# A change to a kernel

A Trainium2 kernel in Tile. Each change is traced through the code before it is run; then its result is given, and at the end why.

## The reference

~~~python
import numpy as np
def setup_inputs():
    batch, seq, dim = 16, 512, 1024
    num_loras = 8
    return {
        "x": np.random.randn(batch, seq, dim).astype(np.float32),
        "router_weights": np.random.randn(dim, num_loras).astype(np.float32),
    }
def reference(x: np.ndarray, router_weights: np.ndarray) -> np.ndarray:
    logits = np.matmul(x, router_weights)
    exp_logits = np.exp(logits - np.max(logits, axis=-1, keepdims=True))
    return (exp_logits / np.sum(exp_logits, axis=-1, keepdims=True)).astype(np.float32)
import numpy as _np_drawn
_drawn = setup_inputs
def setup_inputs():
    _np_drawn.random.seed(160462276)
    return _drawn()
~~~

## The kernel

This version passes the check below.

~~~python
from contextlib import ExitStack
import concourse.bass as bass
import concourse.tile as tile
from concourse import bass_utils, mybir
from concourse.masks import make_identity
from concourse._compat import with_exitstack
@with_exitstack
def kernel_body(
    ctx: ExitStack,
    tc: tile.TileContext,
    x: bass.AP,
    router_weights: bass.AP,
    out: bass.AP,
):
    nc = tc.nc
    P = 128
    B, S, D = x.shape
    D2, N = router_weights.shape
    assert D2 == D
    M = B * S
    KO = D // P
    J = M // P
    x_rows = x.rearrange("b s d -> (b s) d").rearrange("(p j) d -> p j d", p=P)
    out_rows = out.rearrange("b s n -> (b s) n").rearrange("(p j) n -> p j n", p=P)
    fp32 = mybir.dt.float32
    bf16 = mybir.dt.bfloat16
    Exp = mybir.ActivationFunctionType.Exp
    X = mybir.AxisListType.X
    ALU = mybir.AluOpType
    LOADS = [1, 1, 2] + [4] * 14 + [2, 1, 1]
    GROUPS = [8] * 7 + [4, 2, 1, 1]
    assert sum(LOADS) == J and sum(GROUPS) == J
    STORES = {6: (0, 56), len(GROUPS) - 1: (56, J)}
    const = ctx.enter_context(tc.tile_pool(name="const", bufs=1))
    xpool = ctx.enter_context(tc.tile_pool(name="x", bufs=1))
    xtp = ctx.enter_context(tc.tile_pool(name="xT", bufs=4))
    sm = ctx.enter_context(tc.tile_pool(name="sm", bufs=2))
    psum_t = ctx.enter_context(tc.tile_pool(name="psum_t", bufs=4, space=bass.MemoryType.PSUM))
    psum_l = ctx.enter_context(tc.tile_pool(name="psum_l", bufs=3, space=bass.MemoryType.PSUM))
    x_of = []
    with tc.manual_schedule():
        identity = const.tile([P, P], bf16)
        w_f32 = const.tile([P, KO, N], fp32)
        w_bf = const.tile([P, KO, N], bf16)
        outv = const.tile([P, J, N], fp32)
        nc.sync.dma_start(
            out=w_f32[:],
            in_=router_weights.rearrange("(ko ki) n -> ki ko n", ki=P),
        )
        j0 = 0
        for i, r in enumerate(LOADS):
            xb = xpool.tile([P, r, D], bf16, name=f"x_{i}", tag=f"x_{i}")
            nc.gpsimd.dma_start(out=xb[:], in_=x_rows[:, j0:j0 + r, :])
            x_of += [(xb, k) for k in range(r)]
            j0 += r
            if i == 0:
                make_identity(nc, identity)
        nc.vector.tensor_copy(out=w_bf[:], in_=w_f32[:])
        group_of = [(g, k) for g, n in enumerate(GROUPS) for k in range(n)]
        first = [sum(GROUPS[:g]) for g in range(len(GROUPS))]
        logits = {}
        pend = None
        def project(j, xT):
            g, k = group_of[j]
            if k == 0:
                logits[g] = psum_l.tile([P, GROUPS[g], N], fp32, name="lg")
            for ko in range(KO):
                nc.tensor.matmul(
                    logits[g][:, k, :],
                    lhsT=xT[:, ko, :],
                    rhs=w_bf[:, ko, :],
                    start=(ko == 0),
                    stop=(ko == KO - 1),
                )
            if k == GROUPS[g] - 1:
                softmax(g)
        def softmax(g):
            n, a = GROUPS[g], first[g]
            lg = logits.pop(g)
            mx = sm.tile([P, n, 1], fp32, name="mx")
            nc.vector.reduce_max(mx[:, :, 0], lg[:], axis=X)
            ex = sm.tile([P, n, N], fp32, name="ex")
            nc.vector.tensor_tensor(
                out=ex[:], in0=lg[:], in1=mx[:].broadcast_to([P, n, N]), op=ALU.subtract
            )
            ev = sm.tile([P, n, N], fp32, name="ev")
            nc.scalar.activation(ev[:], ex[:], func=Exp)
            ssum = sm.tile([P, n, 1], fp32, name="ssum")
            nc.vector.reduce_sum(ssum[:, :, 0], ev[:], axis=X)
            inv = sm.tile([P, n, 1], fp32, name="inv")
            nc.vector.reciprocal(inv[:], ssum[:])
            nc.vector.tensor_tensor(
                out=outv[:, a:a + n, :], in0=ev[:], in1=inv[:].broadcast_to([P, n, N]), op=ALU.mult
            )
            if g in STORES:
                lo, hi = STORES[g]
                nc.sync.dma_start(out=out_rows[:, lo:hi, :], in_=outv[:, lo:hi, :])
        for j in range(J):
            xb, k = x_of[j]
            pt = psum_t.tile([P, KO, P], bf16, name="pt")
            for ko in range(KO):
                nc.tensor.transpose(pt[:, ko, :], xb[:, k, ko * P:(ko + 1) * P], identity[:])
            xT = xtp.tile([P, KO, P], bf16, name="xT")
            nc.vector.tensor_copy(out=xT[:], in_=pt[:])
            if pend is not None:
                project(*pend)
            pend = (j, xT)
        project(*pend)
_INS = ['x', 'router_weights']
_OUTS = [((16, 512, 8), 'float32')]
def kernel(**inputs):
    import numpy as _np
    import concourse.bacc as _bacc
    import concourse.tile as _tile
    from concourse import mybir as _mybir
    from concourse.bass_utils import run_bass_kernel_spmd as _run
    nc = _bacc.Bacc("TRN2", target_bir_lowering=False, num_devices=1)
    arrays, args = {}, []
    for name in _INS:
        a = _np.ascontiguousarray(inputs[name])
        if a.dtype.kind in "iu":
            a = a.astype(_np.int64)
        arrays[f"in_{name}_dram"] = a
        args.append(nc.dram_tensor(f"in_{name}_dram", a.shape, _mybir.dt.from_np(a.dtype), kind="ExternalInput").ap())
    for i, (shape, dtype) in enumerate(_OUTS):
        dt = _mybir.dt.from_np(_np.dtype(dtype))
        args.append(nc.dram_tensor(f"out_{i}_dram", shape, dt, kind="ExternalOutput").ap())
    with _tile.TileContext(nc) as tc:
        kernel_body(tc, *args)
    r = _run(nc, [arrays], core_ids=[0])
    got = tuple(r.results[0][f"out_{i}_dram"] for i in range(len(_OUTS)))
    return got[0]
~~~

## The check

Each version is built for the chip and then run in the instruction-level simulator with its race detector on. The run must end, and the outputs must be finite and agree with the reference within bounds. A version can fail by a data race, a semaphore race, a deadlock, NaN or inf, wrong values, a read of memory that it has not written, or a refusal by the build. The simulator fills memory that was never written with NaN and refuses most reads of bytes that still belong to an earlier tile. Tile gives a tile its slot at its first write; tiles of one tag take their slots in the order in which the code first writes them, while other ready work may be reordered; a deadlock over slots is found when the kernel is built.

## Change 1, to the kernel above

~~~diff
--- before.py
+++ after.py
@@ -1,8 +1,8 @@
+import copy
 from contextlib import ExitStack
 import concourse.bass as bass
 import concourse.tile as tile
 from concourse import bass_utils, mybir
-from concourse.masks import make_identity
 from concourse._compat import with_exitstack
 @with_exitstack
 def kernel_body(
@@ -27,85 +27,341 @@
     Exp = mybir.ActivationFunctionType.Exp
     X = mybir.AxisListType.X
     ALU = mybir.AluOpType
-    LOADS = [1, 1, 2] + [4] * 14 + [2, 1, 1]
-    GROUPS = [8] * 7 + [4, 2, 1, 1]
-    assert sum(LOADS) == J and sum(GROUPS) == J
-    STORES = {6: (0, 56), len(GROUPS) - 1: (56, J)}
-    const = ctx.enter_context(tc.tile_pool(name="const", bufs=1))
-    xpool = ctx.enter_context(tc.tile_pool(name="x", bufs=1))
-    xtp = ctx.enter_context(tc.tile_pool(name="xT", bufs=4))
-    sm = ctx.enter_context(tc.tile_pool(name="sm", bufs=2))
-    psum_t = ctx.enter_context(tc.tile_pool(name="psum_t", bufs=4, space=bass.MemoryType.PSUM))
-    psum_l = ctx.enter_context(tc.tile_pool(name="psum_l", bufs=3, space=bass.MemoryType.PSUM))
-    x_of = []
-    with tc.manual_schedule():
-        identity = const.tile([P, P], bf16)
-        w_f32 = const.tile([P, KO, N], fp32)
-        w_bf = const.tile([P, KO, N], bf16)
-        outv = const.tile([P, J, N], fp32)
-        nc.sync.dma_start(
-            out=w_f32[:],
-            in_=router_weights.rearrange("(ko ki) n -> ki ko n", ki=P),
-        )
-        j0 = 0
+    LOADS = [4] * 13 + [2, 2, 2] + [1] * 5
+    PIECES = [4, 2, 2]
+    G = 8
+    TRIPS = 29
+    LOOP_T = 2 * TRIPS
+    ALONE = 3
+    DONE = 56
+    assert sum(LOADS) == J - 1 and sum(PIECES) == KO
+    VN, SN = 5, 3
+    place = [16640]
+    def sb(name, shape, dtype):
+        size = mybir.dt.size(dtype)
+        for n in shape[1:]:
+            size *= n
+        at = place[0]
+        place[0] = -(-(at + size) // 64) * 64
+        return nc.alloc_sbuf_tensor_at(name, shape, dtype, offset=at).ap()
+    def ps(name, shape, dtype):
+        return nc.alloc_psum_tensor(name, shape, dtype).ap()
+    with tc.tile_critical():
+        X_AT = place[0]
+        xa = sb("x_all", [P, J, D], bf16)
+        x_f32 = sb("x_f32", [P, LOADS[0], D], fp32)
+        identity = sb("identity", [P, P], bf16)
+        ident = sb("ident", [P, P], fp32)
+        w8 = sb("w8", [KO, P, N], fp32)
+        w_bf = sb("w_bf", [P, KO, N], bf16)
+        outv = sb("outv", [P, J, N], fp32)
+        filler = sb("filler", [P, 512], bf16)
+        xTv = [sb(f"xTv{i}", [P, VN, P], bf16) for i in range(2)]
+        xTs = [sb(f"xTs{i}", [P, SN, P], bf16) for i in range(2)]
+        xTz = [sb(f"xTz{i}", [P, n, P], bf16) for i, n in enumerate(PIECES)]
+        mx = [sb(f"mx{i}", [P, G, 1], fp32) for i in range(2)]
+        ex = [sb(f"ex{i}", [P, G, N], fp32) for i in range(2)]
+        ev = [sb(f"ev{i}", [P, G, N], fp32) for i in range(2)]
+        ssum = [sb(f"ssum{i}", [P, G, 1], fp32) for i in range(2)]
+        inv = [sb(f"inv{i}", [P, G, 1], fp32) for i in range(2)]
+        low = sb("low", [P, ALONE], fp32)
+        ev3 = sb("ev3", [P, ALONE, N], fp32)
+        sum3 = sb("sum3", [P, ALONE, 1], fp32)
+        inv3 = sb("inv3", [P, ALONE, 1], fp32)
+        LG_AT = 0x2000000
+        lg = ps("lg", [P, 2, G, 64], fp32)
+        ptv = [ps(f"ptv{i}", [P, 8, P], bf16) for i in range(2)]
+        pts = [ps(f"pts{i}", [P, 8, P], bf16) for i in range(2)]
+        spare = ps("spare", [P, 512], fp32)
+        extra = ps("extra", [P, 8, 64], fp32)
+        sem = tc.alloc_semaphore
+        s_f = [sem(f"s_f{i}") for i in range(2)]
+        s_w = sem("s_w")
+        s_ld = [sem(f"s_ld{i}") for i in range(len(LOADS))]
+        s_z = [sem(f"s_z{i}") for i in range(len(PIECES))]
+        s_cast = sem("s_cast")
+        s_m = sem("s_m")
+        s_d = sem("s_d")
+        s_id = sem("s_id")
+        s_idb = sem("s_idb")
+        s_fill = sem("s_fill")
+        s_wt = sem("s_wt")
+        s_wb = sem("s_wb")
+        s_xr = sem("s_xr")
+        s_tv = sem("s_tv")
+        s_ts = sem("s_ts")
+        s_cv = [sem(f"s_cv{i}") for i in range(2)]
+        s_cs = [sem(f"s_cs{i}") for i in range(2)]
+        s_zt = [sem(f"s_zt{i}") for i in range(len(PIECES))]
+        s_zc = [sem(f"s_zc{i}") for i in range(len(PIECES))]
+        s_p = sem("s_p")
+        s_ex = sem("s_ex")
+        s_ev = sem("s_ev")
+        s_low = sem("s_low")
+        s_e3 = sem("s_e3")
+        s_out = sem("s_out")
+        s_st = [sem(f"s_st{i}") for i in range(2)]
+        first = [sum(LOADS[:i]) for i in range(len(LOADS))]
+        load_of = [i for i, r in enumerate(LOADS) for _ in range(r)]
+        cols = [sum(PIECES[:i]) for i in range(len(PIECES))]
+        sp = nc.sync
+        for i in range(2):
+            sp.dma_start(
+                out=x_f32[:, 2 * i:2 * i + 2, :], in_=x_rows[:, 2 * i:2 * i + 2, :]
+            ).then_inc(s_f[i], 16)
+        for k in range(LOADS[0]):
+            sp.wait_ge(s_cast, k + 1).then_inc(s_xr, 1)
+        for i in range(1, len(LOADS)):
+            n = min(LOADS[i], LOOP_T + 1 - first[i])
+            if n > 0:
+                sp.wait_ge(s_ld[i], 16).then_inc(s_xr, n)
+        sp.wait_ge(s_z[0], 16)
+        sp.wait_ge(s_out, DONE // G)
+        sp.dma_start(out=out_rows[:, 0:DONE, :], in_=outv[:, 0:DONE, :]).then_inc(s_st[0], 16)
+        sp.wait_ge(s_out, DONE // G + 2)
+        sp.dma_start(out=out_rows[:, DONE:J, :], in_=outv[:, DONE:J, :]).then_inc(s_st[1], 16)
+        for s in s_st:
+            sp.wait_ge(s, 16)
         for i, r in enumerate(LOADS):
-            xb = xpool.tile([P, r, D], bf16, name=f"x_{i}", tag=f"x_{i}")
-            nc.gpsimd.dma_start(out=xb[:], in_=x_rows[:, j0:j0 + r, :])
-            x_of += [(xb, k) for k in range(r)]
-            j0 += r
-            if i == 0:
-                make_identity(nc, identity)
-        nc.vector.tensor_copy(out=w_bf[:], in_=w_f32[:])
-        group_of = [(g, k) for g, n in enumerate(GROUPS) for k in range(n)]
-        first = [sum(GROUPS[:g]) for g in range(len(GROUPS))]
-        logits = {}
-        pend = None
-        def project(j, xT):
-            g, k = group_of[j]
-            if k == 0:
-                logits[g] = psum_l.tile([P, GROUPS[g], N], fp32, name="lg")
-            for ko in range(KO):
-                nc.tensor.matmul(
-                    logits[g][:, k, :],
-                    lhsT=xT[:, ko, :],
-                    rhs=w_bf[:, ko, :],
-                    start=(ko == 0),
-                    stop=(ko == KO - 1),
+            if i:
+                nc.gpsimd.dma_start(
+                    out=xa[:, first[i]:first[i] + r, :], in_=x_rows[:, first[i]:first[i] + r, :]
+                ).then_inc(s_ld[i], 16)
+            if i == 2:
+                nc.gpsimd.memset(ident, 0.0).then_inc(s_m, 1)
+                nc.gpsimd.wait_ge(s_m, 1)
+                nc.gpsimd.affine_select(
+                    out=ident, in_=ident, compare_op=ALU.not_equal, fill=1.0, base=0,
+                    pattern=[[-1, P]], channel_multiplier=1,
+                ).then_inc(s_id, 1)
+                nc.gpsimd.memset(filler, 0.5).then_inc(s_fill, 1)
+        for i, n in enumerate(PIECES):
+            c = slice(cols[i] * P, (cols[i] + n) * P)
+            nc.gpsimd.dma_start(out=xa[:, J - 1, c], in_=x_rows[:, J - 1, c]).then_inc(s_z[i], 16)
+        pe = nc.tensor
+        r_x = [pe.alloc_register(f"rx{c}") for c in range(KO)]
+        r_l = pe.alloc_register("rl")
+        for c, r in enumerate(r_x):
+            pe.reg_mov(r, X_AT + D * 2 + c * P * 2 + (P - 1) * 2)
+        pe.reg_mov(r_l, LG_AT)
+        def at(ap, like, r):
+            return mybir.RegisterAccessPattern(
+                ap=ap, dtype=like.dtype, memsetref=like.tensor.name + "_set",
+                regref=r.name, is_regloc_offset=False, reg_ap_offset=r.name,
+                const_ap_offset=0, const_sub_tensor_id=0,
+            )
+        def again(like, **k):
+            return pe.add_instruction(copy.replace(like, name=f"I-{nc.next_id()}", **k))
+        def turn_ap(b, c):
+            return (ptv if c < VN else pts)[b][:, c if c < VN else c - VN, :]
+        def chunk(b, c):
+            return xTv[b][:, c, :] if c < VN else xTs[b][:, c - VN, :]
+        def loop_turn(b):
+            for c in range(KO):
+                if c == 0:
+                    pe.wait_ge(s_xr, 1)
+                t = again(
+                    turn_like,
+                    ins=(turn_like.ins[0], at([[J * D, P], [1, P]], xa, r_x[c])),
+                    outs=(pe.lower_ap(turn_ap(b, c), opt=False),),
                 )
-            if k == GROUPS[g] - 1:
-                softmax(g)
-        def softmax(g):
-            n, a = GROUPS[g], first[g]
-            lg = logits.pop(g)
-            mx = sm.tile([P, n, 1], fp32, name="mx")
-            nc.vector.reduce_max(mx[:, :, 0], lg[:], axis=X)
-            ex = sm.tile([P, n, N], fp32, name="ex")
-            nc.vector.tensor_tensor(
-                out=ex[:], in0=lg[:], in1=mx[:].broadcast_to([P, n, N]), op=ALU.subtract
+                if c == 0:
+                    t.then_inc(s_xr, -1)
+                if c == VN - 1:
+                    t.then_inc(s_tv, 1)
+                if c == KO - 1:
+                    t.then_inc(s_ts, 1)
+            for c in range(KO):
+                pe.reg_add(r_x[c], r_x[c], D * 2)
+        def turn(j):
+            for c in range(KO):
+                t = pe.transpose(turn_ap(j % 2, c), xa[:, j, c * P:(c + 1) * P], identity)
+                if c == VN - 1:
+                    t.then_inc(s_tv, 1)
+                if c == KO - 1:
+                    t.then_inc(s_ts, 1)
+            return t
+        def multiply(b, dst):
+            for c in range(KO):
+                if c == 0:
+                    pe.wait_ge(s_cv[b], 1)
+                if c == VN:
+                    pe.wait_ge(s_cs[b], 1)
+                if dst is None:
+                    m = again(
+                        mult_like,
+                        ins=(
+                            pe.lower_ap(w_bf[:, c, :], opt=False),
+                            pe.lower_ap(chunk(b, c), opt=False, for_matmul_weights=True),
+                        ),
+                        outs=(at([[2 * G * 64, P], [1, N]], lg, r_l),),
+                        start_tensor_calc=(c == 0),
+                        stop_tensor_calc=(c == KO - 1),
+                    )
+                else:
+                    m = pe.matmul(
+                        dst, lhsT=chunk(b, c), rhs=w_bf[:, c, :],
+                        start=(c == 0), stop=(c == KO - 1),
+                    )
+                if c == 0:
+                    m.then_inc(s_cv[b], -1)
+                if c == VN:
+                    m.then_inc(s_cs[b], -1)
+                if c == KO - 1:
+                    m.then_inc(s_p, 1)
+            if dst is None:
+                pe.reg_add(r_l, r_l, 256)
+                pe.reg_alu(r_l, r_l, -4097, ALU.bitwise_and)
+        def fill():
+            return pe.matmul(spare, lhsT=filler[:, 0:P], rhs=filler, start=True, stop=True)
+        w_ps = extra[:, 0:N, 0:KO]
+        pe.wait_ge(s_id, 1)
+        pe.wait_ge(s_w, 16)
+        for n in range(N):
+            t = pe.transpose(w_ps[:, n, :], w8[:, :, n], ident[0:KO, 0:KO])
+        t.then_inc(s_wt, 1)
+        pe.wait_ge(s_fill, 1)
+        mult_like = fill().ins
+        pe.wait_ge(s_idb, 1)
+        pe.wait_ge(s_xr, 1).then_inc(s_xr, -1)
+        turn_like = pe.transpose(turn_ap(0, 0), xa[:, 0, 0:P], identity).ins
+        turn(0)
+        pe.wait_ge(s_wb, 1)
+        with pe.Fori(0, TRIPS):
+            loop_turn(1)
+            multiply(0, None)
+            fill()
+            loop_turn(0)
+            multiply(1, None)
+            fill()
+        def dst_of(j):
+            if j < J - ALONE:
+                return lg[:, (j // G) % 2, j % G, 0:N]
+            return (lg[:, 0, 0, 0:N], extra[:, 0, 0:N], lg[:, 1, G - 1, 0:N])[j - J + ALONE]
+        for j in range(LOOP_T, J - 2):
+            pe.wait_ge(s_ld[load_of[j + 1]], 16)
+            turn(j + 1)
+            multiply(j % 2, dst_of(j))
+        z_bank = [pts[1][:, 0:PIECES[0], :], ptv[1][:, 0:PIECES[1], :], ptv[0][:, 0:PIECES[2], :]]
+        Z_ORDER = (0, 1, 2)
+        def turn_piece(i):
+            pe.wait_ge(s_z[i], 16)
+            for c in range(PIECES[i]):
+                k = (cols[i] + c) * P
+                t = pe.transpose(z_bank[i][:, c, :], xa[:, J - 1, k:k + P], identity)
+            t.then_inc(s_zt[i], 1)
+        turn_piece(0)
+        turn_piece(1)
+        multiply((J - 2) % 2, dst_of(J - 2))
+        turn_piece(2)
+        todo = [(i, c) for i in Z_ORDER for c in range(PIECES[i])]
+        for k, (i, c) in enumerate(todo):
+            if c == 0:
+                pe.wait_ge(s_zc[i], 1)
+            m = pe.matmul(
+                dst_of(J - 1), lhsT=xTz[i][:, c, :], rhs=w_bf[:, cols[i] + c, :],
+                start=(k == 0), stop=(k == KO - 1),
             )
-            ev = sm.tile([P, n, N], fp32, name="ev")
-            nc.scalar.activation(ev[:], ex[:], func=Exp)
-            ssum = sm.tile([P, n, 1], fp32, name="ssum")
-            nc.vector.reduce_sum(ssum[:, :, 0], ev[:], axis=X)
-            inv = sm.tile([P, n, 1], fp32, name="inv")
-            nc.vector.reciprocal(inv[:], ssum[:])
-            nc.vector.tensor_tensor(
-                out=outv[:, a:a + n, :], in0=ev[:], in1=inv[:].broadcast_to([P, n, N]), op=ALU.mult
-            )
-            if g in STORES:
-                lo, hi = STORES[g]
-                nc.sync.dma_start(out=out_rows[:, lo:hi, :], in_=outv[:, lo:hi, :])
-        for j in range(J):
-            xb, k = x_of[j]
-            pt = psum_t.tile([P, KO, P], bf16, name="pt")
-            for ko in range(KO):
-                nc.tensor.transpose(pt[:, ko, :], xb[:, k, ko * P:(ko + 1) * P], identity[:])
-            xT = xtp.tile([P, KO, P], bf16, name="xT")
-            nc.vector.tensor_copy(out=xT[:], in_=pt[:])
-            if pend is not None:
-                project(*pend)
-            pend = (j, xT)
-        project(*pend)
+        m.then_inc(s_p, 1)
+        act = nc.scalar
+        act.dma_start(
+            out=w8, in_=router_weights.rearrange("(ko ki) n -> ko ki n", ko=KO)
+        ).then_inc(s_w, 16)
+        for k in range(LOADS[0]):
+            if k % 2 == 0:
+                act.wait_ge(s_f[k // 2], 16)
+            act.copy(xa[:, k, :], x_f32[:, k, :]).then_inc(s_cast, 1)
+        def power(g, n):
+            act.wait_ge(s_ex, g + 1)
+            act.activation(ev[g % 2][:, 0:n, :], ex[g % 2][:, 0:n, :], func=Exp).then_inc(s_ev, 1)
+        def power_alone(k):
+            act.wait_ge(s_low, k + 1)
+            act.activation(
+                ev3[:, k, :], dst_of(J - ALONE + k), func=Exp, bias=low[:, k:k + 1]
+            ).then_inc(s_e3, 1)
+        def act_copy(j):
+            act.wait_ge(s_ts, j + 1)
+            act.copy(xTs[j % 2], pts[j % 2][:, 0:SN, :]).then_inc(s_cs[j % 2], 1)
+        for j in range(J - 2):
+            act_copy(j)
+            if j >= G and j % G == 1:
+                power(j // G - 1, G)
+        power(DONE // G, J - ALONE - DONE)
+        power_alone(0)
+        act_copy(J - 2)
+        act.wait_ge(s_zt[0], 1)
+        act.copy(xTz[0], z_bank[0]).then_inc(s_zc[0], 1)
+        power_alone(1)
+        power_alone(2)
+        dve = nc.vector
+        dve.wait_ge(s_id, 1)
+        dve.tensor_copy(out=identity, in_=ident).then_inc(s_idb, 1)
+        dve.wait_ge(s_wt, 1)
+        dve.tensor_copy(out=w_bf, in_=w_ps.rearrange("p n ko -> p ko n")).then_inc(s_wb, 1)
+        def dve_copy(j):
+            dve.wait_ge(s_tv, j + 1)
+            dve.tensor_copy(out=xTv[j % 2], in_=ptv[j % 2][:, 0:VN, :]).then_inc(s_cv[j % 2], 1)
+        def group(g, n):
+            b = g % 2
+            rows = lg[:, b, 0:n, 0:N]
+            def peak():
+                dve.wait_ge(s_p, g * G + n)
+                dve.reduce_max(mx[b][:, 0:n, 0], rows, axis=X).then_inc(s_d, 1)
+            def diff():
+                dve.wait_ge(s_d, 3 * g + 1)
+                dve.tensor_tensor(
+                    out=ex[b][:, 0:n, :], in0=rows, in1=mx[b][:, 0:n, :].broadcast_to([P, n, N]),
+                    op=ALU.subtract,
+                ).then_inc(s_ex, 1)
+            def total():
+                dve.wait_ge(s_ev, g + 1)
+                dve.reduce_sum(ssum[b][:, 0:n, 0], ev[b][:, 0:n, :], axis=X).then_inc(s_d, 1)
+            def recip():
+                dve.wait_ge(s_d, 3 * g + 2)
+                dve.reciprocal(inv[b][:, 0:n, :], ssum[b][:, 0:n, :]).then_inc(s_d, 1)
+            def scale():
+                dve.wait_ge(s_d, 3 * g + 3)
+                dve.tensor_tensor(
+                    out=outv[:, g * G:g * G + n, :], in0=ev[b][:, 0:n, :],
+                    in1=inv[b][:, 0:n, :].broadcast_to([P, n, N]), op=ALU.mult,
+                ).then_inc(s_out, 1)
+            return [peak, diff, total, recip, scale]
+        def low_alone(k):
+            dve.wait_ge(s_p, J - ALONE + k + 1)
+            dve.reduce_max(
+                low[:, k:k + 1], dst_of(J - ALONE + k), axis=X, negate=True
+            ).then_inc(s_low, 1)
+        def dve_piece(i):
+            dve.wait_ge(s_zt[i], 1)
+            dve.tensor_copy(out=xTz[i], in_=z_bank[i]).then_inc(s_zc[i], 1)
+        later = []
+        for j in range(J - 2):
+            dve_copy(j)
+            if j >= G and j % G == 0:
+                later += group(j // G - 1, G)
+            if later:
+                later.pop(0)()
+        assert not later
+        later = group(DONE // G, J - ALONE - DONE)
+        later.pop(0)()
+        later.pop(0)()
+        low_alone(0)
+        dve_copy(J - 2)
+        later.pop(0)()
+        dve_piece(1)
+        dve_piece(2)
+        low_alone(1)
+        low_alone(2)
+        for f in later:
+            f()
+        dve.wait_ge(s_e3, ALONE)
+        dve.reduce_sum(sum3[:, :, 0], ev3, axis=X).then_inc(s_d, 1)
+        dve.wait_ge(s_d, 3 * (DONE // G + 1) + 1)
+        dve.reciprocal(inv3, sum3).then_inc(s_d, 1)
+        dve.wait_ge(s_d, 3 * (DONE // G + 1) + 2)
+        dve.tensor_tensor(
+            out=outv[:, J - ALONE:J, :], in0=ev3, in1=inv3.broadcast_to([P, ALONE, N]), op=ALU.mult
+        ).then_inc(s_out, 1)
 _INS = ['x', 'router_weights']
 _OUTS = [((16, 512, 8), 'float32')]
 def kernel(**inputs):
~~~

### Trace

1. Hunks. The first adds `import copy` and drops `make_identity`. The second replaces the body with a hand-synchronised program inside `tc.tile_critical()`: SBUF tensors at fixed offsets from 16640; PSUM `lg`, `ptv`, `pts`, `spare`, `extra`; semaphores for loads (`s_f`, `s_w`, `s_ld`, `s_z`), hand-offs (`s_xr`, `s_tv`, `s_ts`, `s_cv`, `s_cs`, `s_zt`, `s_zc`, `s_p`), softmax and stores; a TensorE loop `pe.Fori(0, TRIPS)` with register addresses `r_x`, `r_l`; tail code for rows 58 to 63.

2. Constants. `LOADS` sums to 52+6+5 = 63 = J-1, with 21 entries; `first` is 0,4,…,48,52,54,56,58,59,60,61,62. `PIECES` sums to 8.

3. Space per partition. `x_all` 131072, `x_f32` 16384, `identity` 256, `ident` 512, `w8` 4096, `w_bf` 128, `outv` 2048, `filler` 1024, `xTv` 2560, `xTs` 1536, `xTz` 2048, softmax tensors about 1700. The total ends near 180000, well under 224 KiB. PSUM: `lg` 4096 bytes is 2 banks; `ptv` 2, `pts` 2, `spare` 1, `extra` 1. Exactly 8. `LG_AT = 0x2000000` is the PSUM base, and `lg` is allocated first.

4. Setup. `ident` is written by `memset`, then `affine_select` behind `s_m`; TensorE and VectorE wait on `s_id`. The weight transposes are fp32 in and fp32 out into `w_ps[:, n, :]`, giving `w_ps[ki, n, ko]`, and the copy to `w_bf` waits on `s_wt`. `extra` is reused for row 62 only after `pe.wait_ge(s_wb, 1)`. The casting loads are on GpSimd, the plain ones on SP and ScalarE; all legal.

5. `s_xr` count. SP adds 1 for each of rows 0 to 3, then n per load: loads 1 to 12 give 48, loads 13 to 15 give 6, load 16 gives min(1, 59-58) = 1, later loads n ≤ 0. Total 59. TensorE takes 1 for row 0 and 2×29 = 58 in the loop. The counts match, and one sequencer issues the increments in row order. Does the wait see different increments? It is a token count taken by one consumer; the Trainium skill does not say how the simulator treats a decrement.

6. Registers. `r_x[c]` starts at row 1, chunk c, plus `(P - 1) * 2` bytes, with pattern `[[J * D, P], [1, P]]`. Each `loop_turn` adds 2048 bytes, so trip 0 reads rows 1 and 2, trip 28 rows 57 and 58. The extra 254 bytes point at the last element of the chunk, which fits a weight load that reads columns backwards; the lowering that decides this is not printed, so it stays open. `r_l` steps 256 bytes per row, one `lg` slot; row 8 is at 2048 (bank 1); after row 15 the value 4096 is masked by `-4097` back to 0. Row 57 lands in bank 1, slot 1, as `dst_of` expects.

7. Extra transpose. `turn_like` emits one transpose into `turn_ap(0, 0)`, and `turn(0)` rewrites it with the same data. The Trainium skill, in PSUM — Partial Sum Buffer, states that matmuls start and complete in program order, so the two writes are ordered.

8. Reuse of `ptv`/`pts`. TensorE order: turn 0, turn 1, multiply 0, turn 2, multiply 1. Turn 2 rewrites bank set 0 after multiply 0 has waited on `s_cv[0]` and `s_cs[0]`, which fire when both copies of row 0 complete. Closed for every j. VectorE reads `ptv`, ScalarE reads `pts`: different banks.

9. Reuse of `xTv`/`xTs`. `dve_copy(2)` waits `s_tv` ≥ 3, raised by turn 2, which follows all matmuls of multiply 0 that read `xTv[0]`. Same for `act_copy` and `s_ts`. Tokens: `s_cv[b]` is decremented by multiply j before turn j+2 permits the next increment, so it never passes 1.

10. Reuse of `lg`. Group 0 (bank 0): `peak` after `dve_copy(8)` waits `s_p` ≥ 8; `diff` follows `dve_copy(9)`. Meanwhile TensorE writes rows 8 to 15 into bank 1. Multiply 16 rewrites bank 0 after `s_cv[0]` from `dve_copy(16)`. Is `diff` complete by then? `dve_copy(16)` comes after `total`, which waited `s_ev` ≥ 1, raised by `power`, which waited on `s_ex` from `diff`. Ordered by semaphores. `s_d` gains 3 per group, matching 3g+1 to 3g+3. Group 6 pops at j = 56 to 60, so `later` is empty.

11. Softmax buffers. `power(g)` rewrites `ev[b]` behind `s_ex` of group g, whose `diff` is issued on VectorE after `scale` of g-2; `diff(g)` rewrites `ex[b]` after `total(g-2)` waited for that `power`. The `ev` case rests on VectorE's FIFO queue with many waited instructions between; `scale(g-2)` precedes `peak(g)` by more than eight rows.

12. Deadlock in the steady state. ScalarE runs `power(0)` after `act_copy(9)`; it needs `diff`, which needs `dve_copy(9)` (turn 9 done) and `s_p` ≥ 8. Neither needs `act_copy(10)`. No cycle.

13. Tail. The loop over j = 58 to 61 turns rows 59 to 62, waiting on loads 17 to 20. Row 61 goes to `lg` bank 0, last read by `diff` of group 6 at j = 57, and `dve_copy(61)` follows `total(6)`. Group 7 reads rows 56 to 60 in bank 1 after `s_p` ≥ 61. Row 62 goes to `extra`. Row 63 goes to bank 1, slot 7. Does that write collide with `diff(7)`? Its first matmul waits `s_zc[0]`, raised by the ScalarE copy that follows `power(7)`, which waited `s_ex` ≥ 8. Ordered.

14. Same-bank readers. `low_alone(k)` and `power_alone(k)` read one bank, ordered by `s_low`. `z_bank[0]` is `pts[1]` and `z_bank[1]` is `ptv[1]`, last copied for row 61; multiply 61 waited for both. `z_bank[2]` is `ptv[0]`, written after multiply 62 waited on `s_cv[0]` from `dve_copy(62)`. Each piece has one reader behind `s_zt[i]`.

15. Tail liveness. `low_alone(0)` needs `s_p` ≥ 62 (multiply 61, needing only copies of row 61). `power_alone(0)` then frees `act_copy(62)`; multiply 62 proceeds. `dve_piece(2)` needs multiply 62; `low_alone(2)` needs `s_p` = 64, which needs `s_zc[0..2]`, all raised earlier in their queues. `s_d` is 24 after group 7, then 25 and 26 match the final waits. `s_out` reaches 7 for rows 0 to 55 and 9 for the rest; both stores are waited.

16. Weighing. No count, bank or buffer check led to a certain fault. Open points: the 254-byte register offset of step 6, which would give wrong values or an out-of-range read if the read ran forwards, and the decrementing semaphores, which the detector could flag. Neither is shown faulty by printed lines. The riskiest traced access is the row 63 write into `lg` bank 1, closed by `pe.wait_ge(s_zc[i], 1)` behind `power(DONE // G, ...)`. The forecast is a pass, with moderate confidence.

Verdict before the run: it passes the check (chance of passing: 57 in 100).

### Result

The version failed with a semaphore race.

~~~text
SemaphoreRace: PE (I-212) waits for semaphore $135 s_xr >= 1 but is not ordered after PE (I-183) (decremented it to 0), which can make it false again: on hardware the wait may pass before that, after it, or never.
~~~

## Trying a fix

The message says that TensorE's wait `s_xr >= 1` (I-212) is not ordered after its own decrement I-183. Counting instructions, these are likely the wait of `loop_turn(0)` and the first transpose of `loop_turn(1)`. The new `t.then_inc(s_xr, -1)` fires when that transpose completes. Between them stand only waits for row 0's copies, which need turn 0 but not turn 1, so the next wait may take the old token. `m.then_inc(s_cv[b], -1)` repeats the slip: the waits before multiply j+2 prove turn j+1, issued before multiply j. A repair must spend each token in the wait itself, as the line before `turn_like` does. `s_cs[b]` can stay: a true `s_cv[b]` wait for row j+2 proves turn j+2, hence multiply j.

~~~diff
--- before.py
+++ after.py
@@ -160,5 +160,5 @@
             for c in range(KO):
                 if c == 0:
-                    pe.wait_ge(s_xr, 1)
+                    pe.wait_ge(s_xr, 1).then_inc(s_xr, -1)
                 t = again(
                     turn_like,
@@ -166,6 +166,4 @@
                     outs=(pe.lower_ap(turn_ap(b, c), opt=False),),
                 )
-                if c == 0:
-                    t.then_inc(s_xr, -1)
                 if c == VN - 1:
                     t.then_inc(s_tv, 1)
@@ -185,5 +183,5 @@
             for c in range(KO):
                 if c == 0:
-                    pe.wait_ge(s_cv[b], 1)
+                    pe.wait_ge(s_cv[b], 1).then_inc(s_cv[b], -1)
                 if c == VN:
                     pe.wait_ge(s_cs[b], 1)
@@ -204,6 +202,4 @@
                         start=(c == 0), stop=(c == KO - 1),
                     )
-                if c == 0:
-                    m.then_inc(s_cv[b], -1)
                 if c == VN:
                     m.then_inc(s_cs[b], -1)
~~~

The wait now spends its token before TensorE goes on, so a later wait cannot see it. The counts stay: 59 for `s_xr`, one per row for `s_cv`. Buffer reuse still rests on `s_tv` and `s_ts`, raised after the earlier matmuls. Remaining risks are the register addresses with their 254-byte offset and a later race that this early failure hid. The same wait form already ran before the loop, which favours a pass. Chance of passing: 77 in 100.

The patched version passed the check.

With the `s_xr` and `s_cv[b]` waits spending their tokens, the simulator's race detector reports no race; the patch was not run on a chip. The patch cures the fault and gives up no traced overlap: the waits ask for the same counts. The `s_cv[b]` hunk was not tested alone. The pass agrees with leaving `s_cs[b]`, and the code attaches no other decrement to a matmul or transpose. The sentence "A repair must spend each token in the wait itself" was too strict: a wait that orders the next `wait_ge` after the decrement serves as well, as it does for `s_cs[b]`.

## Why change 1 failed

The Trainium skill, in PSUM — Partial Sum Buffer, states that an update attached to an engine instruction fires on completion, while the sequencer waits only for earlier instructions to be dispatched. So a token must be gone before the next wait on it. Before the change Tile generated all the semaphores. By that rule a chip could, in a later trip, read a row whose load has not landed (not run).

The trace in hindsight. Step 5 reached the place and left it at "It is a token count taken by one consumer". The total of 59 is right, but the step assumed that each decrement lands before TensorE's next wait. The code shows two forms: row 0 decrements on the wait, and `loop_turn` decrements on the transpose. Listing the waits between two `s_xr` waits would have shown that none follows that transpose's completion.

Step 9's "it never passes 1" bounds only the top: it does not show that the old token is gone when the next wait looks. Steps 8, 10, 13 and 14 lean on the `s_cv[b]` waits, so step 8's "Closed for every j" was not shown either: a wait in multiply j+2 that passes on the old token no longer proves that the copies of row j+2 are complete.

Step 16 named the decrements as open yet forecast a pass. Its "Neither is shown faulty by printed lines" was false for the decrements, since the printed waits and `then_inc` lines show the missing order. Its other open point, the 254-byte offset, stands unchanged in the patched version, which passed, so it is no fault in the simulator.

To carry over. Where hand-synchronised code uses a semaphore as a token and attaches the decrement to an engine instruction, check that some wait or explicit drain orders the next `wait_ge` on that semaphore after that instruction's completion, or put the decrement on the wait itself. Matching totals and program order on the sequencer do not give that order.
